# A change to a kernel

A Trainium2 kernel in Tile. Each change is traced through the code before it is run; then its result is given, and at the end why.

## The inputs

From the reference program:

~~~python
D_MODEL = 1024
BATCH = 1
SEQ = 512
DEPTH = 2
N_META = 16
Q_BLOCK = 128
GROUP_HEAD_DIM = 64
D_MIX = D_MODEL
ATTN_HEADS = 8
ATTN_HEAD_DIM = 64
D_ATTN = ATTN_HEADS * ATTN_HEAD_DIM
D_CONV = D_MIX // 4
D_SC = D_MIX - D_ATTN - D_CONV
CONV_KERNEL = 31
SC_KERNEL = 3
D_FF = 2816
FFN_KERNEL = 3
RMS_EPS = 1e-6
LN_EPS = 1e-5
IN_SPLITS = (D_ATTN, D_ATTN, D_ATTN, ATTN_HEADS,
             D_CONV, D_CONV,
             D_SC, D_SC, D_SC)
D_IN = sum(IN_SPLITS)
NEG_INF = -1e30
kernel_name = "hymba_style_fox_conformer_shortconv_hybrid"
_drawn_inputs = setup_inputs
def setup_inputs(seed: int = 0) -> dict:
    key = jax.random.key(seed)
    ks = jax.random.split(key, 20)
    f32 = jnp.float32
    def nrm(k, shape, scale):
        return jax.random.normal(k, shape, f32) * scale
    def gain(k, shape):
        return 1.0 + 0.05 * jax.random.normal(k, shape, f32)
    x = jax.random.normal(ks[0], (BATCH, SEQ, D_MODEL), f32)
    meta_tokens = nrm(ks[1], (N_META, D_MODEL), 1.0)
    col_scale = np.ones((D_IN,), np.float32)
    f0 = 3 * D_ATTN
    col_scale[f0:f0 + ATTN_HEADS] = 0.1
    w_in = nrm(ks[2], (DEPTH, D_MODEL, D_IN), D_MODEL ** -0.5) * jnp.asarray(col_scale)
    b_forget = jax.random.uniform(ks[3], (DEPTH, ATTN_HEADS), f32, 3.0, 6.0)
    return {
        "x": x,
        "meta_tokens": meta_tokens,
        "mix_pre_g": gain(ks[4], (DEPTH, D_MODEL)),
        "mix_post_g": gain(ks[5], (DEPTH, D_MODEL)),
        "w_in": w_in,
        "b_forget": b_forget,
        "a_dw_w": nrm(ks[6], (DEPTH, CONV_KERNEL, D_CONV), CONV_KERNEL ** -0.5),
        "a_dw_b": nrm(ks[7], (DEPTH, D_CONV), 0.02),
        "a_ln_g": gain(ks[8], (DEPTH, D_CONV)),
        "a_ln_b": nrm(ks[9], (DEPTH, D_CONV), 0.02),
        "a_pw_w": nrm(ks[10], (DEPTH, D_CONV, D_CONV), D_CONV ** -0.5),
        "sc_conv_w": nrm(ks[11], (DEPTH, SC_KERNEL, D_SC), SC_KERNEL ** -0.5),
        "head_g": gain(ks[12], (DEPTH, D_MIX)),
        "w_out": nrm(ks[13], (DEPTH, D_MIX, D_MODEL), D_MIX ** -0.5),
        "ffn_pre_g": gain(ks[14], (DEPTH, D_MODEL)),
        "ffn_post_g": gain(ks[15], (DEPTH, D_MODEL)),
        "ffn_w_up": nrm(ks[16], (DEPTH, D_MODEL, 2 * D_FF), D_MODEL ** -0.5),
        "ffn_conv_w": nrm(ks[17], (DEPTH, FFN_KERNEL, 2 * D_FF), FFN_KERNEL ** -0.5),
        "ffn_w_down": nrm(ks[18], (DEPTH, D_FF, D_MODEL), D_FF ** -0.5),
    }
def setup_inputs(seed=0):
    import zlib
    import numpy as np
    out = dict(_drawn_inputs(seed))
    spreads = {}
    factors = {'a_ln_b': 4.381}
    for name, (base, spread) in spreads.items():
        noise = np.random.default_rng([zlib.crc32(name.encode()), seed]).standard_normal(out[name].shape)
        drawn = base * np.exp(spread * noise) if base else spread * noise
        out[name] = __import__('jax').numpy.asarray(drawn.astype(out[name].dtype))
    for name, factor in factors.items():
        out[name] = (out[name] * factor).astype(out[name].dtype)
    return out
~~~

## The kernel

This version passes the check below. Parts that the changes do not touch are left out, as marked.

~~~python
from collections import deque
from contextlib import ExitStack
import concourse.bass as bass
import concourse.tile as tile
from concourse import mybir
from concourse._compat import with_exitstack
from concourse.masks import make_identity, make_upper_triangular
F32 = mybir.dt.float32
F32R = mybir.dt.float32r
BF16 = mybir.dt.bfloat16
AF = mybir.ActivationFunctionType
ALU = mybir.AluOpType
P = 128
D = 1024
KD = D // P
L = 528
N_META = 16
H = L // 2
DEPTH = 2
HEADS = 8
DH = 64
CK = 31
DFF = 2816
NF = DFF // P
PARTS = (8, 7, 7)
AHEAD = 2
CHUNK = 1056
WCHUNK = 1024
WIDE = 5
SPLIT = {"w_out": 4, "ffn_w_down": 6}
FIRST = {"w_out": 4, "ffn_w_down": 6}
RMS_EPS = 1e-6
LN_EPS = 1e-5
NEG = -1e30
APART = 2
NRS, NCS, APS = 1, 4, 0
GA = True
WP = 0
YE = YF = 9; YM = 4
# ... lines 40 to 45 stand in the diff
_n = 0
for _name, _w in (("mix_pre_g", 8), ("mix_post_g", 8), ("ffn_pre_g", 8), ("ffn_post_g", 8),
                  ("head_g", 8), ("a_ln_g", 2), ("a_ln_b", 2), ("a_dw_b", 2), ("sc_w", 6),
                  ("a_dw_w", 62), ("ffn_w", 3 * 2 * NF), ("b_forget", 8)):
    _COLS[_name] = _n
    _n += _w
NPV = _n
NGAIN = _COLS["a_ln_b"]
C_Q, C_K, C_V, C_F, C_AV, C_AG, C_SB, C_SC, C_SX = 0, 512, 1024, 1536, 1544, 1800, 2056, 2312, 2568
def chunk_list():
    out = []
    for l in range(DEPTH):
        def win(*spans, k0=0, kn=KD):
            out.append(("w_in", l, k0, kn, spans))
        for j in range(2):
            win((C_AG + P * j, P))
            win((C_AV + P * j, P))
        for kind, j in mixer_steps():
            if kind == "q":
                win((C_Q + P * j, P))
            elif kind == "k":
                win((C_K + P * j, P))
            elif kind == "v":
                spans = [(C_V + 256 * j, 256)] + ([(C_F, HEADS)] if j == 0 else [])
                win(*spans, k0=0, kn=4)
                win(*spans, k0=4, kn=4)
            elif kind in SC_COL:
                win((SC_COL[kind] + P * j, P))
            elif kind == "pw":
                out.append(("a_pw_w", l, 0, 2, [(0, 256)]))
        for m in range(KD):
            out.append(("w_out", l, 0, KD, [(P * m, P)]))
        f0 = 0
        for n in PARTS:
            for f in range(f0, f0 + n):
                out.append(("ffn_w_up", l, 0, KD, [(P * f, P)]))
                out.append(("ffn_w_up", l, 0, KD, [(DFF + P * f, P)]))
            for m in range(KD):
                out.append(("ffn_w_down", l, f0, n, [(P * m, P)]))
            f0 += n
    return out
def chunk_cols(c):
    return sum(n for _, n in c[4])
def wide_ids(chunks):
    out = set(range(1, FIRST["ffn_w_down"]))
    for i, c in enumerate(chunks):
        if c[0] == "w_out" or (c[0] == "ffn_w_down" and c[2] + c[3] == NF):
            m = c[4][0][0] // P
            if m > KD - SPLIT[c[0]] + (c[0] == "w_out") or c[0] == "w_out" and m in (2, 3):
                out.add(i)
            if m == KD - 1:
                out.update(range(i + 2, i + 1 + FIRST[c[0]]))
    return out
SC_COL = {"sc_c": C_SC, "sc_x": C_SX, "sc_b": C_SB}
def mixer_steps():
    return [("sc_c", 0), ("sc_x", 0), ("v", 0), ("q", 0), ("k", 0), ("sc_b", 0), ("q", 1), ("k", 1), ("q", 2),
            ("k", 2), ("v", 1), ("q", 3), ("k", 3), ("sc_c", 1), ("pw", 0), ("sc_x", 1), ("sc_b", 1)]
class Tok:
    def __init__(self, time=None):
        self.time = time
class Slot:
    def __init__(self):
        self.users, self.open, self.buf = [], True, None
    def use(self, *toks):
        self.users += toks
    def close(self, *toks):
        self.users += toks
        self.open = False
    @property
    def time(self):
        if self.open or any(u.time is None for u in self.users):
            return None
        return max((u.time for u in self.users), default=0.0)
class Ring:
    def __init__(self, bufs, taken=()):
        bufs = range(bufs) if isinstance(bufs, int) else bufs
        self.slots = deque(Slot() for _ in range(len(bufs) - len(taken)))
        for i, t in zip(bufs, self.slots):
            t.buf = i
            t.close()
        self.slots.extend(taken)
    def take(self, slot):
        slot.buf = self.slots.popleft().buf
# ... lines 129 to 148 left out
class Flow:
# ... lines 150 to 159 left out
    def op(self, eng, us, fn, after=(), prio=1, lat=0.0, takes=()):
        tok = Tok()
        self.n += 1
        waits = list(after) + [Head(r) for r, _ in takes]
        self.pend.setdefault(eng, []).append((prio, self.n, us, fn, waits, tok, lat, self.now, takes))
        self.free.setdefault(eng, 0.0)
        return tok
    def mm(self, us):
        self.pe += us
        return Tok(self.pe + 0.17)
    def thread(self, gen, first=False):
        self.threads.insert(0 if first else len(self.threads), [gen, [Tok(self.pe)]])
    def grab(self, ring, slot=None, *more):
# ... lines 173 to 191 left out
    def run(self, stop=None):
        while True:
# ... lines 194 to 207 left out
            can = [(r, i) for i, t in enumerate(self.threads) if (r := self.ready(t[1])) is not None]
# ... lines 209 to 217 left out
            if eng is not None:
                self.pend[eng].remove(o)
                _, _, us, fn, _, tok, lat, _, takes = o
# ... lines 221 to 224 left out
                tok.time = start + us + lat
# ... lines 226 to 235 left out
def act_us(n):
    return 0.17 + 0.0009 * n
# ... lines 238 to 246 left out
def tile_hybrid_trunk(ctx: ExitStack, tc: tile.TileContext, xT, wflat, pv_d, out):
# ... lines 248 to 254 left out
    const = ctx.enter_context(tc.tile_pool(name="const", bufs=1))
# ... lines 256 to 262 left out
    def p_rings(pairs=(), s=(), n=()):
        pring[0] = {"mm": Ring(PAIRS, pairs), "s": Ring((2, 3), s), "n": Ring((4, 7), n)}
# ... lines 265 to 277 left out
    ident_r = T(const, [P, P], F32R, "ident_r")
    ident = ident_r.bitcast(F32)
    tri = T(const, [P, P], F32, "tri")
    make_identity(nc, tri)
    nc.gpsimd.tensor_copy(ident_r, tri)
    def mset(t, val):
        nc.gpsimd.memset(t.bitcast(F32), val)
    def const_mat(name, val, dt=F32):
        t = T(const, [P, P], dt, name)
        mset(t, val)
# ... lines 288 to 306 left out
    flow = Flow()
# ... lines 308 to 312 left out
    def load_h(pool, src, prio=0):
        t = T(pool, [P, KD, L], F32, "h", 1)
        at = {(hf, k0): flow.op("sp", dma_us(2 * H), lambda k0=k0, hf=hf: nc.sync.dma_start(
            t[:, k0:k0 + 2, half_sl(hf)], src[:, k0:k0 + 2, half_sl(hf)]), prio=prio + 3 * hf, lat=dma_lat(2 * H))
# ... lines 317 to 352 left out
    ahead = [i for i, c in enumerate(chunks) if c[1] == DEPTH - 1 and c[0] == "w_in"]
    split_w = T(dram, [len(ahead), 2, P, CHUNK], F32, "split_w")
    home = {i: split_w[n] for n, i in enumerate(ahead)}
# ... lines 356 to 359 left out
    def split_ahead():
# ... lines 361 to 369 left out
        for e, t in enumerate((hi, lo)):
# ... lines 371 to 382 left out
    def act(us, fn, *after, **kw):
        return flow.op("act", us, fn, after, **kw)
# ... lines 385 to 388 left out
    def dma(out, in_, *after, **kw):
        return flow.op("sp", 0.35, lambda: nc.sync.dma_start(out, in_), after, **kw)
    class Early:
# ... lines 392 to 403 left out
        def steps(self, m0, hf, i, after):
# ... lines 405 to 412 left out
            while there:
# ... lines 414 to 416 left out
                for m in range(2):
                    mm3({hf: self.t[key][:, m, :z - a]}, ws[m].w, [k], lambda b, k, hf: self.y[k][b][:, a:z],
                        start=n == 0, stop=n == KD - 1)
                    tok = flow.mm(3 * mm_us(z - a))
# ... lines 421 to 434 left out
        flow.now = flow.pe = max([flow.now, flow.pe] + list(flow.free.values()))
# ... lines 436 to 446 left out
    def plan_w(limit, prio=2):
# ... lines 448 to 451 left out
    def plan_block(i, prio):
# ... lines 453 to 456 left out
        slot = Slot()
# ... lines 458 to 475 left out
        if i in home:
# ... lines 477 to 481 left out
            b.tok = flow.op(queue, 2 * dma_us(sz), fetch, filled, prio=prio, lat=dma_lat(sz), takes=[(ring, b.slot)])
# ... lines 483 to 485 left out
        got = flow.op(queue, dma_us(sz), load, behind if queue == "wdma" else (), prio=prio, lat=dma_lat(sz), takes=[(raws, slot)])
        if queue == "sp":
            behind[:] = [got]
        a = act(act_us(sz), high, got, *fetched, prio=prio, takes=[(ring, b.slot)])
        filled[:] = [a]
        b.tok = dve(dve_us(sz), low, a, prio=prio)
# ... lines 492 to 499 left out
    def mm3(dst, w, ks, rhs, start=True, stop=True, cols=slice(None)):
        n = len(ks)
        for i, k in enumerate(ks):
            for p, (a, b) in enumerate(((0, 0), (0, 1), (1, 0))):
                for hf, d in dst.items():
                    nc.tensor.matmul(d, lhsT=w[a][:, k, cols],
# ... lines 506 to 513 left out
    class First:
# ... lines 515 to 518 left out
        def alone(self, hf, both, *ids):
            slots = [(yield from flow.grab(pring[0]["mm" if both else "s"], self.slot[hf, ids[0]]))]
            t = mmt(slots[0].buf) if both else psum[:, slots[0].buf]
            for j, i in enumerate(ids):
                self.ps[hf, i] = t[:, j, :self.n[hf]] if both else t[:, :self.n[hf]]
                yield [self.ws[i].tok]
                for k in range(KD):
                    yield [When(lambda: self.at.get((hf, k)))]
                    mm3({hf: self.ps[hf, i]}, self.ws[i].w, [k], self.rhs, start=k == 0, stop=k == KD - 1)
                    self.tok[hf, i] = flow.mm(3 * mm_us(self.n[hf]))
                    yield
        def steps(self, hf, *group):
            items = [i for b in group for i in b[1:]]
            yield [self.ws[i].tok for i in items]
            for both, *ids in group:
# ... lines 534 to 538 left out
                slot = yield from flow.grab(pring[0]["mm" if both else "s"], self.slot[hf, ids[0]])
                t = mmt(slot.buf) if both else psum[:, slot.buf]
                for j, i in enumerate(ids):
                    self.ps[hf, i] = t[:, j, :self.n[hf]] if both else t[:, :self.n[hf]]
            for k in range(KD):
                yield [When(lambda: self.at.get((hf, k - k % 2)))]
                for i in items:
                    mm3({hf: self.ps[hf, i]}, self.ws[i].w, [k], self.rhs, start=k == 0, stop=k == KD - 1)
                    tok = flow.mm(3 * mm_us(self.n[hf]))
# ... lines 548 to 552 left out
    class Norms:
# ... lines 554 to 563 left out
        def square(self, key, k, src, n, *after, prio=1):
            apart = self.alone.get(key, self.apart.get(key[0], 0))
            s = self.sums.setdefault(key, {"parts": {}})
            us = act_us(2 * n)
# ... lines 568 to 578 left out
                    s["at"] = dve(dve_us(2 * n), lambda: nc.vector.tensor_add(s["acc"]["c"], s["acc"]["c"], box["c"]),
                                  a, s["at"], prio=prio)
# ... lines 581 to 587 left out
        def square_alone(self, key, j, src, n, *after, prio=1):
# ... lines 589 to 592 left out
            box["at"] = [act(act_us(n), squares, *after, prio=prio, takes=[(self.c, slot)])]
            self.sums[key]["parts"][j] = box, slot
            return box["at"][0]
        def factor(self, key, n, out=None):
# ... lines 597 to 601 left out
            for j in range(n_parts):
# ... lines 603 to 612 left out
                tok = flow.mm(len(tiles) * 0.0017 * n)
                slot.close(tok)
            s["free"] = mine = Slot()
            us, vs = act_us(n), dve_us(n)
# ... lines 617 to 621 left out
            b = act(us, lambda: nc.scalar.activation(s["t"], s["t"], AF.Exp, scale=-0.5), a, prio=-1)
# ... lines 623 to 633 left out
    def gained(h, y, a, z, k, g, after, prio):
        return [act(act_us(z - a) + 0.06, lambda i=i: nc.scalar.activation(
            y[:, k + i, a:z], h[:, k + i, a:z], AF.Copy, scale=g[:, k + i:k + i + 1]), after, prio=prio) for i in range(2)]
    def pre_norm(norms, key, hg, hg_at, a, z, at, hf, prio):
# ... lines 638 to 640 left out
        def pair(k, prio):
# ... lines 642 to 645 left out
            c = act(act_us(2 * n), lambda: nc.scalar.copy(hi, y), f, prio=prio)
# ... lines 647 to 650 left out
    def post_norm(norms, key, nkey, h, h_at, a, z, yp, g, g_next, at, hf, prio, out_at, y_out, on_pe=()):
# ... lines 652 to 655 left out
        for k in on_pe:
# ... lines 657 to 661 left out
            else:
                slots = [(yield from flow.grab(pring[0]["mm"]))]
# ... lines 664 to 666 left out
            flow.mm(2 * 0.0017 * n)
            sums[k] = t[:, :, :n], slots
        def pair(k, prio):
# ... lines 670 to 683 left out
            if g_next is not None:
                at[hf, k] = []
                for i in range(2):
                    hi, lo, gc = uhi[:, k + i, a:z], ulo[:, k + i, a:z], g_next[:, k + i:k + i + 1]
                    c = act(act_us(n) + 0.06, lambda i=i, hi=hi, gc=gc: nc.scalar.activation(
                        hi, hk[:, i, :], AF.Copy, scale=gc), f, prio=prio)
# ... lines 690 to 697 left out
        for k in on_pe:
# ... lines 699 to 702 left out
            out_at[hf, k] = act(act_us(2 * n), lambda k=k, t=t: nc.scalar.copy(h[:, k:k + 2, a:z], t),
                                flow.mm(2 * 0.0017 * n), prio=prio)
            for slot in slots:
                slot.close(out_at[hf, k])
    QB = [(0, N_META)] + [(N_META + P * i, P) for i in range(4)]
    P0 = [0, L, 2 * L - P, 3 * L - 3 * P, 4 * L - 6 * P, 5 * L - 10 * P]
    class Front:
# ... lines 710 to 718 left out
        def gated(self, hf, j, tok, rz=None, rz_at=None):
            first, us = self.first, act_us(H)
# ... lines 721 to 726 left out
            b = act(us, lambda: nc.scalar.activation(sig, src, AF.Exp, scale=-1.0), b)
            a = b if rz is None else a
            b = act(us, lambda: nc.scalar.activation(sig, sig, AF.Ln, bias=c_one), b)
            b = act(us, lambda: nc.scalar.activation(sig, sig, AF.Exp, scale=-1.0), b)
# ... lines 731 to 736 left out
    def mixer(l, ypool, first, close_first, spans, front, rz0_at):
# ... lines 738 to 746 left out
        mp = ms.enter_context(tc.tile_pool(name=f"mp{l}", bufs=1, reuse_waits="tile"))
# ... lines 748 to 766 left out
        def renorm(k):
# ... lines 768 to 777 left out
            a = act(act_us(2 * H), lambda: nc.scalar.copy(hi, box["t"]), d, prio=1)
# ... lines 779 to 799 left out
        def sc_c(j):
            t = sc[j] = T(mq, [P, L], F32, "sccx")
            def use(hf, ps, tok, rz=None):
# ... lines 803 to 807 left out
                sc_at[j, "c", hf] = act(act_us(H), lambda: nc.scalar.copy(t[:, c], ps), tok)
# ... lines 809 to 843 left out
        for i, make in ((4, sc_c), (5, sc_x)):
# ... lines 845 to 851 left out
        banks = {"mm": Ring((0, 1)), "s1": Ring((4, 7)), "st": Ring((5, 6)), "acc": Ring((2, 3))}
        rings = {"p": Ring(NPT), "rs": Ring(2)}
        def bank(kind, *more):
            slot = yield from flow.grab(banks[kind], None, *(banks[k] for k in more))
            return psum[:, slot.buf], slot
        def proj(use):
            blk = yield from flow_w()
            w = blk.w
            for hf in range(2):
                d, slot = yield from bank("mm")
                d = d[:, :H]
                for k in range(KD):
                    mm3({hf: d}, w, [k], u_rhs, start=k == 0, stop=k == KD - 1)
                    tok = flow.mm(3 * mm_us(H))
                    if k < KD - 1:
                        yield
                if hf:
                    blk.slot.close(tok)
                slot.close(*use(hf, d, tok))
                yield
        def ytiles(i):
            return (T(ypool, [P, L], F32R, f"yhi{i}"), T(ypool, [P, L], F32R, f"ylo{i}"))
        def rsq(x, slot, eps, tok, prio=1):
            mine = Slot()
            box = {}
            us = act_us(H)
            def ln():
                box["r"], box["t"] = (T(mp, [P, H], F32, f"rs_{i}", 2) for i in "rt")
                nc.scalar.activation(box["r"], x, AF.Ln, bias=c_eps[eps] if eps else 0.0)
            a = act(us, ln, tok, prio=prio, takes=[(rings["rs"], mine)])
            b = act(us, lambda: nc.scalar.activation(box["r"], box["r"], AF.Exp, scale=-0.5), a, prio=prio)
            c = act(us, lambda: nc.scalar.activation(box["t"], box["r"], AF.Square), b, prio=prio)
            d = dve(dve_us(H), lambda: nc.vector.scalar_tensor_tensor(
                box["t"], in0=x, scalar=eps, in1=box["t"], op0=ALU.add, op1=ALU.mult), c, prio=prio)
            slot.close(a, d)
            e = dve(dve_us(H), lambda: nc.vector.scalar_tensor_tensor(
                box["t"], in0=box["t"], scalar=3.0, in1=box["r"], op0=ALU.subtract, op1=ALU.mult), d, prio=prio)
            return box, mine, e
        def head_norm(i, yt, hf, x, slot, eps, tok):
            if hf == 0:
                y[i] = ytiles(i)
            yhi, ylo = y[i]
            c = half_sl(hf)
            box, mine, e = rsq(x, slot, eps, tok)
            f = dve(stt_us(H), lambda: nc.vector.scalar_tensor_tensor(
                yt[:, c], in0=yt[:, c], scalar=gcol("head_g", i), in1=box["t"], op0=ALU.mult, op1=ALU.mult), e)
            mine.close(f)
            g = act(act_us(H), lambda: nc.scalar.copy(yhi[:, c], yt[:, c]), f)
            d = dve(dve_us(H), lambda: nc.vector.tensor_sub(ylo[:, c], yt[:, c], yhi[:, c].bitcast(F32)), g)
            y_at[i, hf] = [g, d]
            return d
        def plain_head_norm(i, yt, sq, toks, waits=()):
            sqs = [act(act_us(H), lambda hf=hf: nc.scalar.activation(sq[:, half_sl(hf)], yt[:, half_sl(hf)], AF.Square),
                       toks[hf], *waits) for hf in range(2)]
            out = []
            for hf in range(2):
                yield [sqs[hf]]
                ps, slot = yield from bank("acc","mm")
                nc.tensor.matmul(ps[:, :H], lhsT=bd, rhs=sq[:, half_sl(hf)], start=True, stop=True)
                out.append(head_norm(i, yt, hf, ps[:, :H], slot, RMS_EPS, flow.mm(4 * mm_us(H))))
                yield
            return out
        def sc_norm(j):
            sq = T(mq, [P, L + 2], F32, "cxp")[:, :L]
            yield from plain_head_norm(6 + j, sc[j], sq, [sc_at[j, "b", hf] for hf in range(2)])
            sc_done[j] = True
        sc_done = {}
        fx = T(ap, [P, 5, HEADS], F32, "fx")
        nc.gpsimd.memset(fx, 0.0)
        vals = T(ap, [P, 5, HEADS, DH], F32, "vals")
        nc.gpsimd.memset(vals[:, 4], 0.0)
        pw_place[0] = lambda: T(mp, [P, 1024], F32R, "pw")
        gt = T(ap, [P, 5, HEADS], F32, "gt")
        causal = T(ap, [P, 400], BF16, "causal")
        nc.gpsimd.memset(causal, 0.0)
        nc.gpsimd.affine_select(out=causal[:, 400 - P:], in_=causal[:, 400 - P:], compare_op=ALU.is_ge, fill=NEG, base=0,
                                pattern=[[-1, P]], channel_multiplier=1)
        kh = [[T(ap, [P, L], F32R, f"k{i}{p}") for p in range(2)] for i in range(4)]
        qh = [[T(ap, [P, L], F32R, f"q{i}{p}") for p in range(2)] for i in range(4)]
        def rows(hd):
            main = DH * (hd % 2)
            aux = DH - main
            return slice(main, main + DH), slice(aux, aux + DH), slice(aux + 32, aux + 33)
        for i in range(4):
# ... lines 936 to 942 stand in the diff
        pts = [T(ap, [P, P0[5]], F32, f"p{i}") for i in range(NPT)]
        for t in pts:
            nc.gpsimd.memset(t[:, P0[4]:], 0.0)
        v_at = {}
        def v_proj(j):
            blks = []
            for _ in range(2):
                blks.append((yield from flow_w()))
            wv = [b.w for b in blks]
            nw = wv[0][0].shape[-1]
            fs, vs = [], []
            def out(b, n, ps, tok):
                src = ps[:n, :256].rearrange("p (h d) -> p h d", d=DH)
                c = _COLS["b_forget"]
                a = act(act_us(256), lambda: nc.scalar.copy(vals[:n, b, 4 * j:4 * j + 4], src), tok)
                vs.append(a)
                if nw == 256:
                    return [a]
                fs.append(dve(0.2, lambda: nc.vector.tensor_add(fx[:n, b, :], ps[:n, 256:nw], pv[:n, c:c + HEADS]),
                              tok, prio=0))
                return [a, fs[-1]]
            for b in range(5):
                n = min(P, L - P * b)
                ps, slot = yield from bank("mm")
                for k in range(KD):
                    w = wv[k // 4]
                    for p, (wi, ui) in enumerate(((0, 0), (0, 1), (1, 0))):
                        nc.tensor.matmul(ps[:n, :nw],
                                         lhsT=(uhi, ulo)[ui][:, k, P * b:P * b + n],
                                         rhs=w[wi][:, k % 4, :],
                                         start=k == 0 and p == 0, stop=k == KD - 1 and p == 2)
                    tok = flow.mm(3 * mm_us(nw))
                    if k < KD - 1:
                        yield
                if b == 4:
                    for blk in blks:
                        blk.slot.close(tok)
                slot.close(*out(b, n, ps, tok))
                yield
            v_at[j] = vs
            if nw > 256:
                flow.thread(forget_gate(fs), True)
        def forget_gate(toks):
            fe = T(ap, [P, 5, HEADS], F32, "fe")
            pre = T(ap, [P, 5, HEADS], F32, "fpre")
            a = act(0.21, lambda: nc.scalar.activation(fe, fx, AF.Abs), *toks, prio=0)
            b = act(0.21, lambda: nc.scalar.activation(fe, fe, AF.Exp, scale=-1.0), a, prio=0)
            b = act(0.21, lambda: nc.scalar.activation(fe, fe, AF.Ln, bias=c_one), b, prio=0)
            c = dve(0.2, lambda: nc.vector.tensor_scalar(fx, in0=fx, scalar1=-1.0, scalar2=0.0, op0=ALU.mult, op1=ALU.max),
                    a, prio=0)
            d = dve(0.2, lambda: nc.vector.tensor_add(fe, fe, fx), b, c, prio=0)
            e = dve(0.1, lambda: nc.vector.memset(pre[:, 0, :], 0.0), prio=0)
            for i in range(4):
                e = dve(0.2, lambda i=i: nc.vector.tensor_add(pre[:, i + 1, :], pre[:, i, :], fe[:, i, :]), d, e, prio=0)
            yield [e]
            ps, slot = yield from bank("s1")
            flat = "p a b -> p (a b)"
            nc.tensor.matmul(ps[:, :5 * HEADS], lhsT=tri, rhs=fe.rearrange(flat), start=True, stop=False)
            nc.tensor.matmul(ps[:, :5 * HEADS], lhsT=ones_f, rhs=pre.rearrange(flat), start=False, stop=True)
            g = dve(0.25, lambda ps=ps: nc.vector.tensor_copy(gt.rearrange(flat), ps[:, :5 * HEADS]), flow.mm(0.9), prio=0)
            slot.close(g)
            yield [g]
            los = []
            for b0, b1 in ((0, 3), (3, 5)):
                ps, slot = yield from bank("s1")
                for b in range(b0, b1):
                    n = min(P, L - P * b)
                    nc.tensor.transpose(ps[:HEADS, P * (b - b0):P * (b - b0) + n], gt[:n, b, :], ident[:n, :n])
                z = min(P * b1, L)
                c = slice(P * b0, z)
                w = z - P * b0
                a = act(act_us(w), lambda ps=ps, c=c, w=w: nc.scalar.copy(g_hl[0][:, c], ps[:HEADS, :w]),
                        flow.mm(0.3 * (b1 - b0)), prio=0)
                los.append(dve(dve_us(w), lambda ps=ps, c=c, w=w: nc.vector.tensor_sub(
                    g_hl[1][:, c], ps[:HEADS, :w], g_hl[0][:, c].bitcast(F32)), a, prio=0))
                slot.close(a, los[-1])
                yield
            for hd in range(4):
                gate_rows(hd, *los)
            g_done.extend(dma(g_dram[l][p], g_hl[p].bitcast(F32), *los, lat=2.0) for p in range(2))
            gate_at["all"] = True
        gate_at, g_done = {}, []
        def gate_rows(hd, *after):
            aux = rows(hd)[1].start
            gate_at[hd] = []
            for p in range(2):
                src = g_hl[p][hd:hd + 1].bitcast(F32) if hd < 4 else g_dram[l][p, hd:hd + 1]
                gate_at[hd].append(dma(kh[hd % 4][0][aux + p:aux + p + 1, :].bitcast(F32), src, *after, lat=2.0))
        q_at, q2_at, k_at, k2_at, st_at, max_at = {}, {}, {}, {}, {}, {}
        def q_proj(j):
            free = [When(lambda hd=hd: st_at.get(hd)) for hd in (2 * j - 4, 2 * j - 3)] if j > 1 else [zero]
            yield free
            zeros = {hd: gp(0.55, lambda hd=hd: nc.gpsimd.memset(qh[hd % 4][0][rows(hd)[2]].bitcast(F32), 0.0))
                     for hd in (2 * j, 2 * j + 1)} if j > 1 else {}
            def high(hd, c, ps):
                main = rows(hd)[0]
                nc.scalar.activation(qh[hd % 4][0][main, c], ps[main], AF.Copy, scale=DH ** -0.5)
            def low(hd, c, ps):
                main, other, _ = rows(hd)
                q1, q2 = qh[hd % 4]
                nc.vector.scalar_tensor_tensor(q2[other, c], in0=ps[main], scalar=DH ** -0.5,
                                               in1=q1[main, c].bitcast(F32), op0=ALU.mult, op1=ALU.subtract)
            def use(hf, ps, tok):
                out = []
                for hd in (2 * j, 2 * j + 1):
                    c = half_sl(hf)
                    a = act(act_us(H), lambda hd=hd: high(hd, c, ps), tok, prio=0)
                    d = dve(dve_us(H), lambda hd=hd: low(hd, c, ps), a, prio=0)
                    q_at.setdefault(hd, [zeros[hd]] if hd in zeros else []).append(a)
                    q2_at.setdefault(hd, []).append(d)
                    out += [a, d]
                return out
            yield from proj(use)
            for hd in (2 * j, 2 * j + 1):
                main = rows(hd)[0]
                q1, q2 = qh[hd % 4]
                q2_at[hd].append(dma(q2[main].bitcast(F32), q1[main].bitcast(F32), *q_at[hd], lat=2.2))
        def k_proj(j):
            def high(hd, c, ps):
                main = rows(hd)[0]
                nc.scalar.copy(kh[hd % 4][0][main, c], ps[main])
            def low(hd, c, ps):
                main = rows(hd)[0]
                k1, k2 = kh[hd % 4]
                nc.vector.tensor_sub(k2[main, c], ps[main], k1[main, c].bitcast(F32))
            def use(hf, ps, tok):
                out = []
                for hd in (2 * j, 2 * j + 1):
                    c = half_sl(hf)
                    a = act(act_us(H), lambda hd=hd: high(hd, c, ps), tok, prio=0)
                    d = dve(dve_us(H), lambda hd=hd: low(hd, c, ps), a, prio=0)
                    q2_at[hd] += [a, d]
                    if hf == 0:
                        k_at[hd, 0] = a
                    else:
                        k_at[hd] = [k_at[hd, 0], a]
                    out += [a, d]
                return out
            yield from proj(use)
            for hd in (2 * j, 2 * j + 1):
                main, other, _ = rows(hd)
                k1, k2 = kh[hd % 4]
                q2_at[hd].append(dma(k2[other].bitcast(F32), k1[main].bitcast(F32), *k_at[hd], lat=2.2))
                if j > 1:
                    gate_rows(hd, *g_done)
            k2_at[j] = True
        def maxima():
            for hd in range(HEADS):
                yield [When(lambda: k_at.get(hd)), When(lambda: q_at[hd] if hd // 2 in k2_at else None),
                       When(lambda: gate_at.get(hd))] + ([When(lambda: begun.get(hd - 1))] if hd else [])
                q1, k1 = qh[hd % 4][0], kh[hd % 4][0]
                mcol = T(mp, [P, 6], F32R, "mcol", 2)
                col_at = []
                for b, (qs, n) in enumerate(QB):
                    end = qs + n
                    pieces = [(0, end)] if end <= 512 else [(0, H), (H, end)]
                    for i, (a, z) in enumerate(pieces):
                        s, slot = yield from bank("s1")
                        s = s[:n, :z - a]
                        nc.tensor.matmul(s, lhsT=q1[:, qs:end], rhs=k1[:, a:z], start=True, stop=True)
                        tok = flow.mm(mm_us(z - a, n))
                        last = z == end
                        def reduce(s=s, n=n, a=a, z=z, last=last, i=i, b=b):
                            junk = T(mp, [P, 400], BF16, "junk")
                            c0 = 400 - P + n - (z - a) if last else 0
                            nc.vector.tensor_tensor_reduce(
                                junk[:n, :z - a], in0=s, in1=causal[:n, c0:c0 + z - a], scale=1.0,
                                scalar=-3e38 if i == 0 else mcol[:n, 5:6].bitcast(F32), op0=ALU.add, op1=ALU.max,
                                accum_out=mcol[:n, b:b + 1] if last else mcol[:n, 5:6])
                        d = dve(dve_us(z - a) + 0.08, reduce, tok, prio=0)
                        slot.close(d)
# ... lines 1114 to 1134 stand in the diff
            ops = list(zip(kh[hd % 4], qh[hd % 4]))
            ka = P * b
            kn = min(P, L - ka)
            n = s1 - s0
            st, slot = yield from bank("st")
            s = st[:kn, :n]
            for i, (k, q) in enumerate(ops):
                nc.tensor.matmul(s, lhsT=k[:, ka:ka + kn], rhs=q[:, s0:s1], start=i == 0, stop=i == 1)
            tok = flow.mm(2 * mm_us(n, kn))
            c0 = P0[b] - ka
            takes = []
            if hd not in p_slot:
                p_slot[hd] = Slot()
                takes = [(rings["p"], p_slot[hd])]
                p_box[hd] = pts[hd % NPT]
            t = p_box[hd]
            e = act(act_us(n), lambda: nc.scalar.activation(t[:kn, c0 + s0:c0 + s1], s, AF.Exp), tok, prio=0, takes=takes)
            slot.close(e)
            at = p_at.setdefault(hd, {})
            at.setdefault(b, []).append(e)
            if s1 < L:
                return tok
            mine = list(at[b])
            at[b].append(gp(0.33, lambda: nc.gpsimd.affine_select(
                out=t[:kn, P0[b]:P0[b] + kn], in_=t[:kn, P0[b]:P0[b] + kn], compare_op=ALU.is_ge, fill=0.0, base=0,
                pattern=[[1, kn]], channel_multiplier=-1), *mine, prio=0))
            if b in (1, 2, 3):
                ps = psums[hd % 2]
                w = L - ka
                d, src = ps[:, ka - P:], t[:, P0[b]:P0[b] + w]
                first = [*s_free.get(hd - 2, []), *at[0]] if b == 1 else [p_sum[hd]]
                in0 = t[:, P:L] if b == 1 else d
                p_sum[hd] = dve(dve_us(w), lambda: nc.vector.tensor_add(d, in0, src), at[b][-1], *first, prio=0)
            if b == 4:
                p_at[hd, "all"] = [x for v in at.values() for x in v] + [p_sum[hd]]
            return tok
        psums = [T(ap, [P, L - P], F32, f"psum{i}") for i in range(2)]
        p_sum, s_free = {}, {}
        att, acc_at, norm_at, norm_mm = {}, {}, {}, {}
        def weighing():
            flat = slice(N_META, L)
            for pr in range(HEADS // 2):
                pair = (2 * pr, 2 * pr + 1)
                yield [When(lambda: v_at.get(pr // 2))] + [When(lambda hd=hd: p_at.get((hd, "all"))) for hd in pair]
                x, x_slot = yield from bank("acc")
                y, y_slot = yield from bank("acc")
                z, z_slot = yield from bank("s1")
                def both(d, lhsT, rhs, start, stop):
                    for e, hd in enumerate(pair):
                        nc.tensor.matmul(d[DH * e:DH * (e + 1)], lhsT=lhsT(hd), rhs=rhs(hd), start=start, stop=stop)
                us = 0.18
                for b in range(5):
                    s0 = max(N_META, P * b)
                    val = lambda hd, b=b: vals[:, b, hd, :]
                    if b == 0:
                        both(z[:, :N_META], val, lambda hd: p_box[hd][:, :N_META], True, True)
                        us += 0.22
                    both(x[:, s0 - N_META:L - N_META], val,
                         lambda hd, b=b, s0=s0: p_box[hd][:, P0[b] + s0 - P * b:P0[b + 1]], b == 0, b == 4)
                    us += max(0.22, 4 * mm_us(L - s0))
                one = lambda hd: root
                both(z[:, N_META:2 * N_META], one, lambda hd: p_box[hd][:, :N_META], True, True)
                both(y[:, :P - N_META], one, lambda hd: p_box[hd][:, N_META:P], True, True)
                both(y[:, P - N_META:L - N_META], one, lambda hd: psums[hd % 2], True, False)
                both(y[:, L - 2 * N_META:L - N_META], one, lambda hd: p_box[hd][:, P0[4]:], False, True)
                us += 0.44 + 4 * mm_us(P - N_META) + 4 * mm_us(L - P)
                tok = flow.mm(us)
                for hd in pair:
                    p_slot[hd].close(tok)
                    s_free[hd] = [tok]
                yt, sq = T(mp, [P, L], F32, "yta", 2), T(mp, [P, L], F32, "sq", 2)
                s2 = T(mp, [P, L], F32, "s2", 1)
                zq = T(mp, [P, 2 * N_META], F32, "zq", 2)
                waits = norm_at.get(pr - 2, [zero])
                w = L - N_META
                a = act(act_us(w), lambda: nc.scalar.activation(s2[:, flat], y[:, :w], AF.Square), tok, *s2_at, prio=0)
                c = act(act_us(w), lambda: nc.scalar.activation(sq[:, flat], x[:, :w], AF.Square), tok, *waits, prio=0)
                g = act(act_us(2 * N_META), lambda: nc.scalar.activation(zq, z[:, :2 * N_META], AF.Square), tok, prio=0)
                h0 = act(act_us(N_META), lambda: nc.scalar.copy(yt[:, :N_META], z[:, :N_META]), tok, *waits)
                h1 = act(act_us(w), lambda: nc.scalar.copy(yt[:, flat], x[:, :w]), tok, *waits)
# ... lines 1215 to 1224 left out
        def exponentials():
            for hd in range(HEADS):
                yield [When(lambda: max_at.get(hd)), When(lambda: q2_at.get(hd))]
                for b in range(5):
                    spans = [(0, N_META), (N_META, L)] if b == 0 else [(P * b, L)]
                    for s0, s1 in spans:
                        tok = yield from logits(hd, b, s0, s1)
# ... lines 1232 to 1235 left out
        def att_norms():
            for pr in range(HEADS // 2):
# ... lines 1238 to 1240 left out
                for hf in range(2):
                    ps, slot = yield from bank("s1")
                    nc.tensor.matmul(ps[:, :H], lhsT=bd, rhs=sq[:, half_sl(hf)], start=True, stop=True)
                    toks.append(flow.mm(4 * mm_us(H)))
# ... lines 1245 to 1247 left out
        def conv_tail(blk):
# ... lines 1249 to 1252 left out
            us, vs = act_us(H), dve_us(H)
            at = {}
            for hf in range(2):
                c = half_sl(hf)
                ps, slot = yield from bank("acc","mm")
                for j in range(2):
                    nc.tensor.matmul(ps[:, :H], lhsT=om_c, rhs=conv[j][:, c], start=j == 0, stop=j == 1)
                tok = flow.mm(8 * mm_us(H))
# ... lines 1261 to 1268 left out
            def silu(j, c, box, mine, e):
# ... lines 1270 to 1274 left out
                g = act(us, lambda: nc.scalar.activation(s, n, AF.Exp, scale=-1.0), f)
                g = act(us, lambda: nc.scalar.activation(s, s, AF.Ln, bias=c_one), g)
                g = act(us, lambda: nc.scalar.activation(s, s, AF.Exp, scale=-1.0), g)
# ... lines 1278 to 1280 left out
            for hf in range(2):
                c = half_sl(hf)
                yield [at[hf, 0], at[hf, 1]]
                ps, slot = yield from bank("acc","mm")
                for j in range(2):
                    nc.tensor.matmul(ps[:, :H], lhsT=om_c, rhs=sq[j][:, c], start=j == 0, stop=j == 1)
                box, mine, e = rsq(ps[:, :H], slot, LN_EPS, flow.mm(8 * mm_us(H)))
# ... lines 1288 to 1292 left out
            for m in range(2):
                yield ends
                yt = T(mq, [P, L], F32, "cacc", 2)
                for hf in range(2):
                    ps, slot = yield from bank("acc","mm")
                    mm3({hf: ps[:, :H]}, w, range(2), lambda b, k, hf: a2[k][b][:, half_sl(hf)],
                        cols=slice(P * m, P * (m + 1)))
                    tok = flow.mm(6 * mm_us(H))
# ... lines 1301 to 1324 left out
        def then(name, gen):
# ... lines 1326 to 1329 left out
            if over >= {"maxima", "fill"} and name in ("maxima", "fill"):
                pair = list(banks["mm"].slots)
                banks["mm"].slots = banks["s1"].slots
                early.begin(0, 0, PAIRS[0], *pair)
            if over >= attention and name in attention:
                pair = list(banks["acc"].slots)
                banks["acc"].slots = banks["s1"].slots
# ... lines 1337 to 1346 left out
        early.begin(2, 1, 4, *banks["s1"].slots)
        return y, y_at, early, opened[0]
    def finish(norms, h, h_at, spans, ks, rhs, y_at, yp, gpost, gpre, nsplit, first=None, rz=None, scaled=None,
# ... lines 1350 to 1356 left out
        def evac(m, hf, src, tok, slot):
            a, z = spans[hf]
            d = yp[:, m:m + 2, a:z]
            if merge:
# ... lines 1361 to 1363 left out
                y_out[hf, m] = [act(act_us(n[hf]) + 0.06, lambda i=i: nc.scalar.activation(
                    d[:, i, :], d[:, i, :], AF.Copy, scale=gpost[:, m + i:m + i + 1]), a, prio=0.6 * hf) for i in range(2)] if GA else []
                return
            es = [act(act_us(n[hf]) + 0.06, lambda i=i: nc.scalar.activation(
                d[:, i, :], src[:, i, :], AF.Copy, scale=gpost[:, m + i:m + i + 1]), tok, prio=0) for i in range(2)]
# ... lines 1369 to 1375 left out
        def evac_alone(m, i, src, tok):
# ... lines 1377 to 1381 left out
            y_out.setdefault((hf, m), []).append(act(act_us(n[hf]) + 0.06, lambda: nc.scalar.activation(
                d, d, AF.Copy, scale=gpost[:, m + i:m + i + 1]), b, prio=0.6))
# ... lines 1384 to 1389 left out
        def products():
            m1 = KD - nsplit
            for m0, z in [(m, m + 2) for m in range(0, m1, 2)] + [(m1, KD)]:
                for hf in range(2):
# ... lines 1394 to 1396 left out
                    if m0 == 0:
# ... lines 1398 to 1400 left out
                        for _ in range(2):
                            slots.append((yield from flow.grab(pring[0]["mm"])))
                        t = [mmt(x.buf) for x in slots]
                        for group in (ks[:-1], ks[-1:]):
                            for h in range(2):
                                for i in range(2):
                                    yield [ws[i].tok]
                                    for k in group:
                                        yield y_at(k)
                                        mm3({h: t[h][:, i, :n[h]]}, ws[i].w, [k], rhs, start=k == ks[0], stop=k == ks[-1])
                                        tok = flow.mm(3 * mm_us(n[h]))
# ... lines 1412 to 1417 left out
                    for m in range(m0, z, 2):
                        slot = yield from flow.grab(pring[0]["mm"])
                        t = mmt(slot.buf)
                        es = []
                        for i in range(2):
                            b = ws[m + i]
                            yield [b.tok]
                            for k in ks:
                                yield y_at(k)
                                mm3({hf: t[:, i, :n[hf]]}, b.w, [k], rhs, start=k == ks[0], stop=k == ks[-1])
                                tok = flow.mm(3 * mm_us(n[hf]))
# ... lines 1429 to 1437 left out
        def ends(hf):
# ... lines 1439 to 1442 left out
            if first is None:
                for k in range(0, KD, 2):
                    dma(out[:, k:k + 2, a - N_META:z - N_META], h[:, k:k + 2, a:z], out_at[hf, k])
            elif merge:
                for k in range(0, KD, 4):
                    dma(h_dram[:, k:k + 4, a:z], h[:, k:k + 4, a:z], out_at[hf, k], out_at[hf, k + 2])
# ... lines 1449 to 1480 left out
    after_mixer = [next(i for i, c in enumerate(chunks) if c[0] == "w_out" and c[1] == l and i in wide) for l in range(DEPTH)]
    after_first = [next(i for i, c in enumerate(chunks) if c[0] == "ffn_w_up" and c[1] == l) + FIRST["w_out"] + 3
                   for l in range(DEPTH)]
    after_down = next(i for i, c in enumerate(chunks) if c[1] == 1) + FIRST["ffn_w_down"]
# ... lines 1485 to 1490 left out
    with tc.tile_pool(name="pre", bufs=2, reuse_waits="tile") as sp, tc.manual_schedule(engines=every):
# ... lines 1492 to 1504 left out
        for k in range(KD):
            hk, hi, lo, gc = h[:, k, :H], u_raw[0][k], u_raw[1][k], g0[:, k:k + 1]
            c = act(act_us(H) + 0.06, lambda hk=hk, hi=hi, gc=gc: nc.scalar.activation(hi, hk, AF.Copy, scale=gc),
# ... lines 1508 to 1516 left out
        def normed(hf, prio):
# ... lines 1518 to 1522 left out
            for k in range(0, KD, 2):
# ... lines 1524 to 1528 left out
                hi = act(act_us(2 * H), lambda k=k: nc.scalar.copy(uhi[:, k:k + 2, c], h[:, k:k + 2, c]), *f,
# ... lines 1530 to 1549 left out
    for l in range(DEPTH):
# ... lines 1551 to 1566 left out
        for (one, also), i in zip(taken, (3, 7)):
# ... lines 1568 to 1570 left out
        with tc.tile_pool(name=f"fp{l}", bufs=2, reuse_waits="tile") as fp:
# ... lines 1572 to 1587 left out
            def scaled_half(hf, r_at):
                a, z = i_spans[hf]
                for i, t in enumerate(zs):
# ... lines 1591 to 1611 left out
            def gate_conv(t, src, dst):
                nc.scalar.activation(dst, src[:, 2:2 + 2 * fw], AF.Copy, scale=wtap(2, t))
# ... lines 1614 to 1616 left out
            def ffn_gate(f):
                cs = []
                for e, t in enumerate((f, NF + f)):
# ... lines 1620 to 1635 left out
            for part, nf in enumerate(PARTS):
# ... lines 1637 to 1718 left out
~~~

## The check

Each version is built for the chip and then run in the instruction-level simulator with its race detector on. The run must end, and the outputs must be finite and agree with the reference within bounds. A version can fail by a data race, a semaphore race, a deadlock, NaN or inf, wrong values, a read of memory that it has not written, or a refusal by the build. The simulator fills memory that was never written with NaN and refuses most reads of bytes that still belong to an earlier tile. Tile gives a tile its slot at its first write; tiles of one tag take their slots in the order in which the code first writes them, while other ready work may be reordered; a deadlock over slots is found when the kernel is built.

## Change 1, to the kernel above

~~~diff
--- before.py
+++ after.py
@@ -40,6 +40,7 @@
 WE = 0.5
 NPT = 3
 LATE = 6
+MAX_LAT = 4.0
 WARM, WARM_US = 20, 5.6
 GP_DMA = 0.75
 _COLS = {}
@@ -936,7 +937,7 @@
             _, other, mrow = rows(i)
             aux = other.start
             mset(kh[i][0][other], 0.0)
-            mset(kh[i][0][mrow], 1.0)
+            mset(kh[i][0][mrow], -1.0)
             mset(qh[i][0][aux:aux + 32], 1.0)
             mset(qh[i][0][aux + 32:aux + 64], 0.0)
         g_hl = [T(mp, [P, L], F32, "sq", 2)[:HEADS].bitcast(F32R) for _ in range(2)]
@@ -1114,21 +1115,10 @@
                         yield
                     col_at.append(d)
                 mrow = rows(hd)[2]
-                at = []
-                for group in (QB[:4], QB[4:]):
-                    yield [col_at[QB.index(g)] for g in group]
-                    ps, slot = yield from bank("s1")
-                    c0, c1 = group[0][0], group[-1][0] + group[-1][1]
-                    for qs, n in group:
-                        b = QB.index((qs, n))
-                        nc.tensor.matmul(ps[:1, qs - c0:qs - c0 + n], lhsT=mcol[:n, b:b + 1],
-                                         rhs=ident_r[:n, :n], start=True, stop=True)
-                    tok = flow.mm(0.07 * len(group))
-                    at.append(act(act_us(c1 - c0), lambda ps=ps, c0=c0, c1=c1: nc.scalar.activation(
-                        q1[mrow, c0:c1], ps[:1, :c1 - c0], AF.Copy, scale=-1.0), tok, prio=0))
-                    slot.close(at[-1])
-                    yield
-                max_at[hd] = at
+                row = q1[mrow].bitcast(F32)
+                cols = mcol.bitcast(F32)
+                max_at[hd] = [dma(row[:, qs:qs + n], cols[:n, b:b + 1].rearrange("p o -> o p"), col_at[b], lat=MAX_LAT)
+                              for b, (qs, n) in enumerate(QB)]
         begun = {}
         p_slot, p_box, p_at = {}, {}, {}
         def logits(hd, b, s0, s1):
~~~

### Trace

1. The diff, hunk by hunk.
   - Hunk 1 adds the constant `MAX_LAT = 4.0`.
   - Hunk 2 sets row `mrow` of each first K tile `kh[i][0]` to -1.0 instead of 1.0.
   - Hunk 3 removes the two PE passes that turned the columns of `mcol` into a row in an "s1" PSUM bank, and the ScalarE copy with `scale=-1.0` into `q1[mrow]`. In their place five DMAs on the SP queue read `mcol` columns in SBUF and write `q1[mrow, qs:qs+n]` in SBUF. `max_at[hd]` becomes the list of their tokens.

2. `MAX_LAT` is defined at module level and used only as `lat=MAX_LAT`. `dma(out, in_, *after, **kw)` forwards it to `flow.op`, where it enters `tok.time = start + us + lat`. It shapes the planned order and adds no wait on the chip, so the name is sound.

3. Does the sign still come out? Before, K row 1.0 times Q row -max gave -max in each logit. Now K row -1.0 times Q row +max gives -max again. `mrow` is `aux+32`; `gate_rows` writes `aux+0` and `aux+1` of `kh[..][0]`, and `k_proj.high` writes only `main`. Row -1.0 therefore survives for heads 0 to 7, with head 4 reusing tile 0. In the maxima matmul the Q row is 0.0: from `mset(qh[i][0][aux + 32:aux + 64], 0.0)` for heads 0 to 3 and from `zeros` for heads 4 to 7. Minus one times zero leaves the maxima alone. The sign change is consistent.

4. Is `col_at[b]` the right token for each block? `col_at.append(d)` sits at the indentation of the body of `for b`, outside `for i`, so there is one entry per block. First trip: b=0, end=16, one piece, `accum_out=mcol[:16, 0:1]`. Middle: b=2, end=272, one piece into column 2. Last: b=4, end=528 exceeds 512, pieces (0,264) and (264,528); the second has `last` true and writes column 4. The appended `d` is that last reduce. Five entries, indexed 0 to 4: each DMA is planned after its column.

5. What waits left with the removed block? The "s1" slot grabs and closes left together, so no bank stays held. The `yield [col_at...]` left, but each DMA carries its own `col_at[b]`. `exponentials` still waits for `max_at.get(hd)`. The row is written after the max matmuls that read `q1`, since a reduce follows each matmul; `logits` reads `q1` through the tile, so the tracked read after write covers the DMA. `mcol` has 2 buffers: head 2's first reduce needs head 0's five DMA reads finished. Those DMAs depend only on head 0's reduces, so no cycle appears here.

6. Dtypes. `mcol` is F32R and its reduces write it as such; both sides of the DMA are bitcast to F32, so no cast arises, and SP may issue it. The destination `row[:, qs:qs+n]` has shape [1, n] on one partition, and the ranges 0..16, 16..144, 144..272, 272..400, 400..528 fill 528 elements exactly. The destination is ordinary.

7. The source: `cols[:n, b:b + 1].rearrange("p o -> o p")`. `cols[:n, b:b+1]` has dims p (count n, step one row of the 6-element tensor) and o (count 1). After the rearrange dim 0 is o, count 1, and dim 1 is p, count 16 or 128, stepping a whole partition per element. Does an SBUF operand of a DMA allow that? The Trainium skill's DMA page says the DGE takes the partition from dim 0 only and applies later steps inside that partition's row, and that neuron-cc rejects the plain transposed form with NCC_IBIR661/662, while blocked forms get through and mis-address. A [n,1] column turned into [1,n] by swapping its two dims is the plain transposed form.

8. Could another reading rescue it? The same page exempts a destination walked through a DGE shape register; this is a source with a static pattern. The other on-chip DMAs printed, such as `q2[main]` from `q1[main]` and `kh[...][aux + p:aux + p + 1, :]` from `g_hl[p][hd:hd + 1]`, keep partitions in dim 0 on both sides, so none of them exercises this form. The DRAM bounce `g_dram` is used for heads 4 and up but also from partition rows.

9. If the operand were let through and addressed as the chip does, block 1 would read partition 0 at element 1 + 6p of the tile: p=0 gives max of query 0 in that block, p=1 gives element 7, past the 6-element row. By p=127 it is element 763, about 3 KiB beyond the tile's start, in whatever `mp` holds there. That would be a read out of bounds, with wrong maxima behind it. If instead the pattern were resolved by flat partition indexing, the row would hold the right maxima and the change would work. The printed lines do not decide which treatment the simulator has, and the rejection comes before either.

10. Weighing. Sign, tokens, buffers, dtypes and the removed waits hold. The one fault is the transposed SBUF source of the five DMAs, present on every schedule and for every head. The first place it is met is the build, which is expected to refuse the operand; an out-of-bounds read ranks second. A pass would need flat indexing of partitions in dim 1, against the stated rule. The forecast is a refusal by the build, held with moderate confidence.

Verdict before the run: the build refuses it (chance of passing: 27 in 100).

### Result

The version was refused by the build.

~~~text
ValueError: I-1080: neuron-cc cannot compile the DMA traced at kernel.py:391. Its source access pattern on mcol_126_1037 is [[1, 1], [6, 16], [1, 1]] ([step, count] in elements, after Bass reshaped it to match the other side), starting at element 0. Dim 0 has a step of 1, but dim 0 on SB visits partitions, which are 6 elements apart in this tensor. To stay inside one partition, make that partition dim 0 with a count of 1 and put the steps in later dims, for example tile[p : p + 1, :].rearrange("o (a b) -> o a b", b=...). To visit several partitions, step a multiple of 6 elements, or issue one DMA for each step of dim 0.
  line 1706, in kernel: r = _run(nc, [arrays], core_ids=[0])
~~~

## Trying a fix

Step 7 found this fault. The message's source on `mcol`, `[[1, 1], [6, 16], [1, 1]]`, is `cols[:16, 0:1]` after `rearrange("p o -> o p")`: the step of 6 elements, one row of `mcol`, has left dim 0. A repair must keep partitions in dim 0; this one turns the column in DRAM.

~~~diff
--- before.py
+++ after.py
@@ -354,4 +354,5 @@
     ahead = [i for i, c in enumerate(chunks) if c[1] == DEPTH - 1 and c[0] == "w_in"]
     split_w = T(dram, [len(ahead), 2, P, CHUNK], F32, "split_w")
+    max_dram = T(dram, [DEPTH, HEADS, L, 1], F32, "max_dram")
     home = {i: split_w[n] for n, i in enumerate(ahead)}
     due, calls = deque(), [0]
@@ -1118,6 +1119,7 @@
                 row = q1[mrow].bitcast(F32)
                 cols = mcol.bitcast(F32)
-                max_at[hd] = [dma(row[:, qs:qs + n], cols[:n, b:b + 1].rearrange("p o -> o p"), col_at[b], lat=MAX_LAT)
-                              for b, (qs, n) in enumerate(QB)]
+                stored = [dma(max_dram[l][hd, qs:qs + n], cols[:n, b:b + 1], col_at[b], lat=2.0)
+                          for b, (qs, n) in enumerate(QB)]
+                max_at[hd] = [dma(row, max_dram[l][hd:hd + 1].rearrange("h q o -> h (q o)"), *stored, lat=MAX_LAT)]
         begun = {}
         p_slot, p_box, p_at = {}, {}, {}
~~~

Each store reads `[n, 1]` from `mcol` with partitions in dim 0 and writes n adjacent DRAM elements. The five spans fill 528, and one load returns them as a `[1, 528]` row, planned after every store and ordered by the tracked DRAM tile, as `g_dram` already is. Each layer and head has its own region, so nothing is reused. Risks are the new tile's handling in the `dram` pool, mostly unprinted, and later faults the refusal hid, such as slot order for `mcol`. Chance of passing: 77 in 100.

The patched version passed the check.

The pass confirms that the bounce through `max_dram` cures the fault; the patched version was not run on a chip. PE and ScalarE stay free of the turning, as the change intended. It gives up the direct SBUF to SBUF copy: six DMAs a head in place of five, and the one load waits for all five stores, where each block's row part waited only for its own column. DRAM is one place for the turning, not the only one: before the change the PE did it. The forecast's remarks on the `dram` pool and on how `g_dram` is ordered rest on left-out lines.

## Why change 1 failed

On SBUF, dim 0 of a DMA's access pattern visits partitions, so it has to step whole rows of the tensor, and a walk over several partitions belongs there. The rule comes from the message and from the Trainium skill's page "DMA: Bandwidth & Descriptors", by which the DGE takes the partition from dim 0 only. Before the change no DMA read `mcol`: its columns were matmul operands with partitions in dim 0, and the PE turned them into a row.

The trace in hindsight. Step 7 decided it: it found the partition walk pushed to dim 1 behind a count of 1 and expected the build to refuse it, which it did. Step 9's arithmetic holds: 1 + 6·127 = 763, about 3 KiB at 4 bytes each. Its open doubt, how the simulator would treat the pattern, was not run, since the build refused the version. The patched version supports steps 3 to 5: the -1.0 row, the `col_at[b]` tokens and the removed waits stand unchanged there. Step 5 leans partly on the tile tracking, and step 8 speaks only of the printed DMAs, without harm to the finding.

To carry over. When a change makes a DMA turn an SBUF column into a row, write out the source pattern as [step, count] and check that dim 0 steps whole partitions and that no later dim steps to another partition. The rearrange here, which puts the column axis first, is refused by the build; by the skill's DMA page, a blocked form whose dim 0 steps correctly can still build and mis-address. The plain `[n, 1]` slice keeps the walk in dim 0.
